# A change to a kernel

A Trainium2 kernel in raw Bass. Each change is traced through the code before it is run; then its result is given, and at the end why.

## The inputs

From the reference program:

~~~python
D_MODEL = 1024
BATCH = 1
SEQ = 1024
DEPTH = 2
HEAD_DIM = 64
POOL_WIDTH = D_MODEL // 4
POOL_WINDOWS = (2, 4, 8, 16)
N_POOL_GROUPS = len(POOL_WINDOWS)
POOL_GC = POOL_WIDTH // N_POOL_GROUPS
ATTN_WIDTH = D_MODEL - POOL_WIDTH
N_ATTN_HEADS = ATTN_WIDTH // HEAD_DIM
DIL_PATTERNS = ((128, 1), (512, 4), (2048, 16))
HEADS_PER_PATTERN = N_ATTN_HEADS // len(DIL_PATTERNS)
ROT_DIM = HEAD_DIM // 4
ROPE_THETA = 500000.0
BLK = 128
D_FF = 4 * D_MODEL
PLE_DIM = 256
EPS = 1e-6
DEPTH_2 = 1
ATT_HEAD_DIM = 64
D_ATT = D_MODEL // 2
N_ATT_HEADS = D_ATT // ATT_HEAD_DIM
D_CONV = D_MODEL // 2
N_CONV_GROUPS = 8
CONV_WIDTH = 31
Q_BLOCK = 128
LN_EPS = 1e-5
GATE_INIT_STD = 0.02
DEEPNORM_ALPHA = (2 * DEPTH_2) ** 0.25
DEEPNORM_BETA = (8 * DEPTH_2) ** -0.25
IN_WIDTHS = (D_ATT, D_ATT, D_ATT, D_ATT, D_CONV, D_CONV, D_CONV, D_MODEL, D_MODEL)
D_IN = sum(IN_WIDTHS)
_first_inputs = second_inputs
_narrow_inputs = second_inputs
_drawn_inputs = setup_inputs
def setup_inputs(seed=0):
    out = dict(first_inputs(seed))
    for name, value in second_inputs(seed + 1).items():
        if name != "x":
            out[name + "_2"] = value
    return out
def setup_inputs(seed=0):
    import zlib
    import numpy as np
    out = dict(_drawn_inputs(seed))
    spreads = {}
    factors = {'norm1': 4.762,
     'pool_scale': 5.034,
     'norm3': 200.0,
     'norm2': 8.0,
     'p': 4.289,
     'w_gate': 6.149,
     'w_ple': 4.282}
    for name, (base, spread) in spreads.items():
        noise = np.random.default_rng([zlib.crc32(name.encode()), seed]).standard_normal(out[name].shape)
        drawn = base * np.exp(spread * noise) if base else spread * noise
        out[name] = __import__('jax').numpy.asarray(drawn.astype(out[name].dtype))
    for name, factor in factors.items():
        out[name] = (out[name] * factor).astype(out[name].dtype)
    return out
~~~

## The kernel

This version passes the check below. Parts that the changes do not touch are left out, as marked.

~~~python
import math
import numpy as np
import concourse.bass as bass
from concourse import mybir
F32 = mybir.dt.float32
F32R = mybir.dt.float32r
I32 = mybir.dt.int32
ALU = mybir.AluOpType
ACT = mybir.ActivationFunctionType
P = 128
KC = 8
S = 1024
# ... lines 13 to 20 left out
PART_A, PART_B, FFN, GATE, PANELS = 20, 28, 36, 100, 108
BLOCKS, UP = 8, 4
UNITS = 6
GROUPS = 3
# ... lines 25 to 73 left out
    return TAKEN * l + 32 * b + i
def ffn_use(b, r, k):
    return 24 * b + (2 * r + up_order(b, r).index(k) if r < UP else 2 * UP + 4 * (r - UP) + k)
def use_drained(l, use):
    b, i = divmod(use, 24)
    if i < 2 * UP:
        return TAKEN * l + 32 * b + i + 1
    j, k = divmod(i - 2 * UP, 4)
    return drain_no(l, b, UP + j, k if b == LAST else (C11, U2, C12, C21)[k]) + 1
HID_SUMS = [(T1, 0), (T1, 1), (T2, 0), (T3, 0), (T4, 0), (T2, 1), (T3, 1), (T4, 1)]
HID_LOWS = [(B11, 0), (T1, 0), (B11, 1), (T1, 1), (B22, 0), (T2, 0), (T3, 0), (B21, 0), (T4, 0),
            (B22, 1), (T2, 1), (T3, 1), (B21, 1), (T4, 1)]
HID_HIGHS = [(B11, 0), (T1, 0), (B11, 1), (T1, 1), (B22, 0), (T2, 0), (T3, 0), (B21, 0), (T4, 0),
             (B22, 1), (T2, 1), (T3, 1), (B21, 1), (T4, 1)]
HID_COPIES = [(T3, 0), (T2, 0), (T3, 1), (T2, 1), (T4, 0), (T4, 1)]
LAST_HIDS = 2 * UP
def last_hid(r, hf):
    return 1 + 2 * (r // 2) + hf
def hid_before(table, l):
    return (len(table) * LAST + (LAST_HIDS if table in (HID_LOWS, HID_HIGHS) else 0)) * l
def hid_no(table, l, b, x, i):
    return hid_before(table, l) + len(table) * b + table.index((x, i))
# ... lines 96 to 106 stand in the diff
        at.setdefault(m, []).append((k, job))
    def put_a(u, *job):
        put(2 * PART_A + u // len(CHUNKS_A), u % len(CHUNKS_A), *job)
    put(3, 4, "stat", 0)
    put(5, 4, "stat", 1)
    for hf in range(2):
        put(UP_AT[hf], 7, "stat2", hf)
        put(GATE_AT + 2 * hf, 7, "stat3", hf)
        for c in range(2):
            put(late_at(1 + 2 * hf, c), 2, "turn_p", c, hf)
    for unit in range(UNITS - 1):
# ... lines 118 to 125 stand in the diff
            put(26 + c, 0 + 4 * hf, "pool", c, hf)
    put(28, 3, "stat_in", 0)
    put(28, 6, "shares", 0)
    for hf in range(2):
        put(30 + 2 * hf, 0, "turn_w", 0, hf)
        put(30 + 2 * hf, 4, "spread", 0, hf, 0)
        put(31 + 2 * hf, 0, "spread", 0, hf, 1)
# ... lines 133 to 140 stand in the diff
        put_a(45 + 14 * hf, "turn_w", 1, hf)
        for g in range(GROUPS):
            put_a(49 + 14 * hf + 3 * g, "spread", 1, hf, g)
    for m in at:
        at[m].sort(key=lambda x: x[0])
    return at
WEAVE = weave()
SIDE_KINDS = ("stat", "turn_v", "pool", "turn_w", "spread", "stat2", "turn_p", "stat3")
SIDE = [job for m in sorted(WEAVE) for _, job in WEAVE[m] if job[0] in SIDE_KINDS]
ROOTS = ("stat", "stat2", "stat3")
SIDE_AT = {job: i for i, job in enumerate(SIDE)}
def side_no(l, *job):
    return l * len(SIDE) + SIDE_AT[job]
HN1_FIRST = 16
POOLED, SHARED0, SHARED1, HN2, HN3, HN1, SOURCES = 0, 4, 10, 16, 32, 48, 64
def source_no(l, kind, i, hf):
    base = HN1_FIRST + l * SOURCES + kind
    if kind in (POOLED, HN2):
        return base + 2 * i + hf
    if kind == HN3:
        return base + HN3_ORDER.index((i, hf))
    if kind in (SHARED0, SHARED1):
# ... lines 163 to 171 left out
    at = HN3_ORDER.index((i, hf)) if kind == Y_HN3 else 2 * i + hf
    return Y_FIRST + l * (Y_ALL - 64) + (kind if kind == Y_HN2 else kind - 64) + at
def y_no(l, kind, i, hf):
    at = HN3_ORDER.index((i, hf)) if kind == Y_HN3 else 2 * i + hf
# ... lines 176 to 189 left out
ROUNDS = [(qb, part, min(HALF, P * (qb + 1) - HALF * part)) for qb in range(8) for part in range(1 + qb // 4)]
# ... lines 191 to 193 left out
    at = {}
# ... lines 195 to 207 left out
        at[m].sort(key=lambda x: x[0])
# ... lines 209 to 240 left out
def has_prev(g, j):
    return (g == 0 and j > 0) or (g == 1 and j % 2 == 1)
def two_blocks(nc, x, p, positions, norm1, w_in, pool_w, pool_scale, w_out, norm2, w_up, w_down,
# ... lines 244 to 247 left out
    SCALE = 64 ** -0.5
# ... lines 249 to 251 left out
    def place(name, shape, dt=F32, at=None):
        size = 4 * int(np.prod(shape[1:]))
        offset = cursor[0] if at is None else at
        if at is None:
            cursor[0] += -(-size // 32) * 32
        return nc.alloc_sbuf_tensor_at(name, shape, dt, offset=offset)
    TILE = 4 * S
# ... lines 259 to 280 left out
    at_spare = cursor[0]
    p_raw = place("p_raw", [P, 4, 256])
    s_half = place("s_half", [P, HALF])
    ident = place("ident", [P, P])
# ... lines 285 to 300 left out
    rope_c = place("rope_c", [P, S], at=at_h)
    rope_s = place("rope_s", [P, S], at=at_h + TILE)
    q_t = [place(f"q_t{i}", [P, S], at=at_h + (2 + 3 * i) * TILE) for i in range(2)]
    k_t = [place(f"k_t{i}", [P, S], at=at_h + (3 + 3 * i) * TILE) for i in range(2)]
    v_t = [place(f"v_t{i}", [P, 8, P], at=at_h + (4 + 3 * i) * TILE) for i in range(2)]
    hx = place("hx", [P, 6, S], at=at_P + 10 * TILE)
    pool_u = place("pool_u", [P, 2, S], at=at_Q)
    pool_lo = place("pool_lo", [P, 2, S], F32R, at=at_Q)
    mix = place("mix", [P, 2, S], at=at_Q + 2 * TILE)
    pool_hi = place("pool_hi", [P, 2, S], F32R, at=at_Q + 2 * TILE)
    attn = [place("attn0", [P, 3, S], at=at_Q + 4 * TILE), place("attn1", [P, 3, S], at=at_Q + 10 * TILE)]
    shared_hi = [place("shared_hi0", [P, 3, S], F32R, at=at_Q + 7 * TILE), place("shared_hi1", [P, 3, S], F32R, at=at_P)]
    shared_lo = [place("shared_lo0", [P, 3, S], F32R, at=at_Q + 4 * TILE), place("shared_lo1", [P, 3, S], F32R, at=at_P + 3 * TILE)]
    swapped_rows = place("swapped_rows", [P, S], at=at_Q + 13 * TILE)
    probs = place("probs", [P, 2, 2, 256], at=at_Q + 14 * TILE)
    rows = place("rows", [P, HALF], F32R, at=at_Q + 15 * TILE)
    rows_hi, rows_lo = rows[0:6, :], rows[32:38, :]
    probs_t = place("probs_t", [P, 2, 2, 256], at=at_ple + 1024)
    assert at_tmp == at_ple + 3072
    v_feat = place("v_feat", [P, S], at=at_sumsq)
    mask_pair = place("mask_pair", [P, P], at=at_spare)
    sel_made = place("sel_made", [P, GROUPS, P], at=at_spare + 512)
# ... lines 323 to 329 stand in the diff
    total = place("total", [P, 8, 2], at=at_spare + 3680)
    weights = place("weights", [P, 8, GROUPS, 2], at=at_spare + 3744)
    hid_hi = [place(f"hid_hi{x}", [P, 2, HALF], F32R, at=at_P + x * TILE) for x in range(7)]
    hid_lo = [place(f"hid_lo{x}", [P, 2, HALF], F32R, at=at_P + (7 + x) * TILE) for x in range(7)]
    hid_sums = [place(f"hid_sums{x}", [P, 2, HALF], at=at_P + (7 + x) * TILE) for x in range(7)]
    w_sums = place("w_sums", [P, 2, KC, P], at=at_w_lo)
    at_row1 = (at_spare, at_P + 14 * TILE)
    at_a22 = (at_P + 15 * TILE + 2048, at_P + 15 * TILE)
    row1_hi = [place(f"row1_hi{i}", [P, 4, P], F32R, at=at_row1[i]) for i in range(2)]
    row1_lo = [place(f"row1_lo{i}", [P, 4, P], F32R, at=at_row1[i] + 2048) for i in range(2)]
    a22_hi = [place(f"a22_hi{i}", [P, 2, P], F32R, at=at_a22[i]) for i in range(2)]
    a22_lo = [place(f"a22_lo{i}", [P, 2, P], F32R, at=at_a22[i] + 1024) for i in range(2)]
    p_turned = place("p_turned", [P, 2, HALF], at=at_P + 12 * TILE)
    p1_copy = place("p1_copy", [P, HALF], at=at_ple + 1024)
    x_raw = place("x_raw", [P, 8, D], at=at_Q + 4 * TILE)
    pos_int = place("pos_int", [P, 8], I32, at=at_Q + 15 * TILE)
    pos = place("pos", [P, 8], at=at_Q + 15 * TILE + 64)
    rate = place("rate", [P, 8], at=at_Q + 15 * TILE + 128)
    ang = place("ang", [P, 64], at=at_Q + 15 * TILE + 512)
    turns = place("turns", [P, 64], at=at_Q + 15 * TILE + 768)
    tables = place("tables", [P, 3, 64], at=at_Q + 15 * TILE + 1024)
    at_rope = at_ple
# ... lines 352 to 360 left out
    assert at_rstd + 4 * TILE <= at_spare + 4096
# ... lines 362 to 385 left out
    side, scores, turned, attend_bank = bank[3], bank[4:6], (bank[6], bank[2]), bank[7]
# ... lines 387 to 392 left out
    stats_d = nc.dram_tensor("stats_scratch", (DEPTH, 2, S, GROUPS, 4), F32, kind="Internal").ap()
# ... lines 394 to 439 left out
    scored = sem("scored")
    probs_turned = sem("probs_turned")
    attended = sem("attended")
# ... lines 443 to 454 left out
    probs_taken = sem("probs_taken")
    attn_taken = sem("attn_taken")
# ... lines 457 to 468 left out
    max_ready = sem("max_ready")
# ... lines 470 to 543 left out
    def half_cols(hf):
        return slice(hf * HALF, hf * HALF + HALF)
# ... lines 546 to 582 left out
    def step_no(l, unit, s):
        return (l * UNITS + unit) * STEPS + s
# ... lines 585 to 589 left out
    def _(sp):
        def load(g):
# ... lines 592 to 594 left out
            if g < ALL:
                l, n = divmod(g, PANELS)
                cols = slice((n - PART_A) % 8 * P, (n - PART_A) % 8 * P + P)
                if n < PART_A:
                    c, group = (n - 2) // 3 // GROUPS, (n - 2) // 3 % GROUPS
                    at = n if n < 2 else 2 + 6 * ((n - 2) % 3) + 2 * group + c
                    src = w_in_d[l][:, :, at * P:at * P + P]
# ... lines 602 to 605 left out
                elif n < FFN:
                    src = w_out_d[l][:, 3:8:2, cols]
                elif n < GATE:
# ... lines 609 to 614 left out
                    src = w_up_d[l][:, :, f:f + P]
                else:
                    src = w_gate_d[l][:, :, (n - GATE) * P:(n - GATE) * P + P]
            else:
                m = g - ALL
                if m < QKV:
                    src, f = w_in2_d, 16 + m // 2 + 4 * (m % 2)
                elif m < Z_ATT:
                    src, f = w_in2_d, (m - QKV) // 3 + 4 * ((m - QKV) % 3)
                elif m < G_ATT:
                    src, f = w_in2_d, 12 + m - Z_ATT
                elif m < Z_CONV:
                    src, f = (w_ap_d, (m - G_ATT) // 2) if m % 2 else (w_in2_d, 28 + (m - G_ATT) // 2)
                elif m < G_CONV:
                    src, f = w_in2_d, 24 + m - Z_CONV
                elif m < W_OUT2:
                    src, f = (w_cp_d, (m - G_CONV) // 2) if m % 2 else (w_in2_d, 36 + (m - G_CONV) // 2)
# ... lines 632 to 636 left out
                src = src[:, :, f * P:(f + 1) * P]
            sp.dma_start(w_raw[:, slot, 0:chunks_of(g)], src).then_inc(raw_loaded[slot], 16)
# ... lines 639 to 652 left out
        def reload(l, k, dst):
            sp.wait_ge(spilled[k], 16 * (l + 1))
            sp.dma_start(dst, h_d[l, k]).then_inc(reloaded[k], 16)
# ... lines 656 to 733 left out
        for dst, src in ((ln_gain, ln_g_2), (ln_shift, ln_b_2)):
            sp.dma_start(dst[:], src.partition_broadcast(P).rearrange("p o d -> p (o d)")).then_inc(ln_loaded, 16)
# ... lines 736 to 743 left out
    def _(pool):
# ... lines 745 to 750 left out
        g.memset(ident[:], 0.0).then_inc(const_step, 1)
        const_settled()
        g.affine_select(out=ident[:], in_=ident[:], compare_op=ALU.not_equal, fill=1.0, base=0, pattern=[[-1, P]], channel_multiplier=1).then_inc(consts_made, 1)
# ... lines 754 to 758 left out
        def split(n):
# ... lines 760 to 769 left out
            for part, ks in enumerate((slice(0, at), slice(at, kc))):
# ... lines 771 to 775 left out
        def split_pair(n):
            slot, nth, buf, raw = n % 2, pair_no(n), pair_no(n) % 2, pair_raw(n)
# ... lines 778 to 790 left out
            g.tensor_tensor(row1_lo[buf][:], raw[:, :, 0:P], row1_hi[buf][:].bitcast(F32), ALU.subtract).then_inc(row1_ready, 1)
            pool.wait_ge(pair_hi, 3 * nth + 2)
            g.tensor_tensor(a22_lo[buf][:], a22, a22_hi[buf][:].bitcast(F32), ALU.subtract).then_inc(w_ready, 1)
# ... lines 794 to 806 left out
        def lower_p(l, c, hf):
            at = (slice(None), 6 + c, half_cols(hf))
# ... lines 809 to 814 left out
        def window(dst, src, w, part=slice(0, P)):
            g.tensor_tensor(dst[part, 0:w], src[part, 0:w], ones[part, 0:w], ALU.mult).then_inc(mix_step, 1)
            mixed()
            g.tensor_tensor(dst[part, w:S], src[part, w:S], src[part, 0:S - w], ALU.add).then_inc(mix_step, 1)
            mixed()
        a, bb = mix[:, 0], mix[:, 1]
        wide, narrow = slice(64, P), slice(0, 64)
# ... lines 822 to 852 left out
        def attention_consts(l):
# ... lines 854 to 861 left out
            blocks = sel_made[:].rearrange("p g (e m) -> p g e m", e=2)
            g.affine_select(out=blocks, in_=blocks, compare_op=ALU.not_equal, fill=1.0, base=0,
                            pattern=[[-2, GROUPS], [-1, 2], [0, 64]], channel_multiplier=1).then_inc(sel_step, 1)
            pool.wait_ge(sel_step, 5 * l + 3)
            g.affine_select(out=blocks, in_=blocks, compare_op=ALU.not_equal, fill=1.0, base=-32,
                            pattern=[[-2, GROUPS], [-1, 2], [0, 64]], channel_multiplier=1).then_inc(sel_step, 1)
            pool.wait_ge(sel_step, 5 * l + 4)
            g.tensor_tensor(sel[:], sel_made[:], one.broadcast_to([P, GROUPS, P]), ALU.mult).then_inc(sel_step, 1)
# ... lines 870 to 904 left out
        def split_part(n, part):
            nonlocal hi_made
            slot, at = n % 2, (chunks_of(n) + 1) // 2
            ks = slice(0, at) if part == 0 else slice(at, chunks_of(n))
# ... lines 909 to 918 left out
        pool.wait_ge(exped, DEPTH * UNITS * STEPS * 2)
# ... lines 920 to 966 left out
        def add_x(c):
# ... lines 968 to 971 left out
            for hf in range(2):
                cols = half_cols(hf)
                dst = x_early[c][hf][:] if c < 4 else x_late[:, c - 4, cols]
                g.tensor_tensor(dst, Q_hi[:, c, cols].bitcast(F32), Q_lo[:, c, cols].bitcast(F32), ALU.add).then_inc(x_added, 1)
# ... lines 976 to 990 left out
    def _(pe):
# ... lines 992 to 1021 left out
            l, before = (no - 1) // len(SIDE), SIDE[(no - 1) % len(SIDE)]
            kind, args = before[0], before[1:]
            if kind in ROOTS:
                pe.wait_ge(rooted, stat_no(l, ROOTS.index(kind), *args) + 1)
            elif kind == "turn_v":
                pe.wait_ge(v_taken, v_no(l, *args) + 1)
            elif kind == "pool":
                pe.wait_ge(source_ready, source_no(l, POOLED, *args) + 1)
            elif kind == "turn_w":
                pe.wait_ge(rows_lo_ready, 2 * (2 * l + args[0]) + args[1] + 1)
            elif kind == "spread":
                pe.wait_ge(shared, 6 * (2 * l + args[0]) + 3 * args[1] + args[2] + 1)
            else:
                pe.wait_ge(p_copied, p_no(l, *args) + 1)
        def sum_features(l, hf, squares_summed, *job):
            side_starts(l, *job)
            pe.wait_ge(summed, squares_summed)
            t.matmul(side, ones[:], sumsq[:, half_cols(hf)], start=True, stop=True).then_inc(side_done, 1)
        def turn_v(l, unit, b):
            side_starts(l, "turn_v", unit, b)
            pe.wait_ge(half_free, half_no(l, 4 + 3 * unit, 1) + 1)
            for j in range(4):
# ... lines 1044 to 1076 stand in the diff
                rows = slice(64 * e, 64 * e + 64)
                mm = t.matmul(scores[e][:, at:at + (j + 1 - first) * P], q_t[buf][rows, j * P:j * P + P],
                              k_t[buf][rows, first * P:(j + 1) * P], start=True, stop=True)
# ... lines 1080 to 1095 stand in the diff
            pe.wait_ge(mix_done, 2 * l + 2)
            pe.wait_ge(pool_bd_loaded, 64 * (l + 1))
            t.matmul(side, pool_bd[:, c], pool_u[:, c, half_cols(hf)], start=True, stop=True).then_inc(side_done, 1)
        def turn_w(l, c, hf):
            side_starts(l, "turn_w", c, hf)
            pe.wait_ge(share_step, 8 * (2 * l + c) + 8)
            for j in range(4):
                mm = t.transpose(side[0:6, j * P:j * P + P], weights[:, 4 * hf + j].rearrange("p g e -> p (g e)"), ident[:])
            mm.then_inc(side_done, 1)
        def spread(l, c, hf, g):
            side_starts(l, "spread", c, hf, g)
            pe.wait_ge(rows_lo_ready, 2 * (2 * l + c) + hf + 1)
            pe.wait_ge(attn_consts, l + 1)
            pe.wait_ge(sel_step, 5 * l + 5)
            t.matmul(side, sel[:, g], rows[:], start=True, stop=True).then_inc(side_done, 1)
        def turn_p(l, c, hf):
            side_starts(l, "turn_p", c, hf)
            pe.wait_ge(p_loaded, 16 * (2 * l + hf + 1))
            for b in range(4):
                mm = t.transpose(side[:, b * P:b * P + P], p_raw[:, b, c * P:c * P + P], ident[:])
            mm.then_inc(side_done, 1)
        def woven(l, m, k):
            for at, job in WEAVE.get(m, ()):
# ... lines 1119 to 1129 left out
                elif kind == "step":
# ... lines 1131 to 1139 left out
        def turn_x(i):
# ... lines 1141 to 1144 left out
            for b in range(4):
                mm = t.transpose(x_banks[i % 2][:, b * P:b * P + P], x_raw[:, 4 * hf + b, k * P:k * P + P], ident[:])
            mm.then_inc(x_turned, 1)
        def half_starts(no):
# ... lines 1149 to 1153 left out
            elif l < DEPTH and m == 2 * PART_B:
                pe.wait_ge(probs_taken, (l + 1) * UNITS * STEPS)
        def half(l, n, hf):
# ... lines 1157 to 1175 left out
        def use_starts(l, use):
            if use >= 5:
                pe.wait_ge(drained, use_drained(l, use - 5))
            elif use < 2:
                pe.wait_ge(probs_taken, (l + 1) * UNITS * STEPS)
                pe.wait_ge(attn_taken, (l + 1) * UNITS * STEPS)
# ... lines 1182 to 1199 left out
        def pair_down(l, b, j):
            r = UP + j
            g = l * PANELS + FFN + 2 * UP * b + r
            slot, nth, buf = g % 2, pair_no(g), pair_no(g) % 2
            sums = {s: (w_hi[:, slot, 2 * i:2 * i + 2], w_lo[:, slot, 2 * i:2 * i + 2]) for i, s in enumerate((S1, S2, S3, S4))}
            parts = {A11: (row1_hi[buf][:, 0:2], row1_lo[buf][:, 0:2]), A12: (row1_hi[buf][:, 2:4], row1_lo[buf][:, 2:4]),
                     A22: (a22_hi[buf][:], a22_lo[buf][:]), **sums}
# ... lines 1207 to 1227 left out
        def plain_pair(l, j):
# ... lines 1229 to 1232 left out
            for k, (e, hf) in enumerate(PLAIN):
                to = use_starts(l, ffn_use(LAST, r, k))
                for i in range(UP):
# ... lines 1236 to 1239 left out
                    x, cols = last_hid(i, hf), slice(e * P, e * P + P)
# ... lines 1241 to 1257 left out
        for l in range(DEPTH):
            for m in range(4):
                half(l, *panel_of(m))
            for n in range(2, FFN):
                for hf in range(2):
                    half(l, n, hf)
# ... lines 1264 to 1272 left out
            for f in range(KC):
                for hf in range(2):
                    half(l, GATE + f, hf)
                    half_ple(l, f, hf)
        def turn_v2(c, b):
# ... lines 1278 to 1282 left out
            for j in range(4):
                at = (4 * b + j) * P
                mm = t.transpose(turn_banks[b][:, j * P:j * P + P], att2[:, c, at:at + P], ident[:])
            mm.then_inc(v2_turned, 1)
        def meet(c, g):
# ... lines 1288 to 1292 left out
            for kb in range(7, 5 - 2 * g, -1):
                at = max(0, 7 - kb - 2 * g) * P
                for e in range(2):
                    rows = slice(64 * e, 64 * e + 64)
# ... lines 1297 to 1299 left out
        def turn_weights(c, r):
            nth, blocks = len(ROUNDS) * c + r, ROUNDS[r][2] // P
# ... lines 1302 to 1304 left out
            for e in range(2):
                if nth:
                    pe.wait_ge(z_taken, 2 * (nth - 1) + e + 1)
                for i in range(blocks):
                    mm = t.transpose(turn_banks[e][:, i * P:i * P + P], weight[:, nth % 2, e, i * P:i * P + P], ident[:])
                mm.then_inc(z_turned, 1)
        def score(c, r):
            nth, buf, (qb, part, n) = len(ROUNDS) * c + r, c % 2, ROUNDS[r]
# ... lines 1313 to 1317 left out
            for e in range(2):
                rows = slice(64 * e, 64 * e + 64)
                mm = t.matmul(score_bank[:, e, 0:n], q2[buf][rows, qb * P:qb * P + P], k2[buf][rows, first:first + n], start=True, stop=True)
# ... lines 1321 to 1385 left out
        def ln_sum(src, n):
            pe.wait_ge(ln_step, n)
            for half in range(2):
                mm = t.matmul(aux[1][:, half * HALF:half * HALF + HALF], ones[:], src[:, half * HALF:half * HALF + HALF], start=True, stop=True)
# ... lines 1390 to 1404 left out
        def turn_x2(nh, t):
# ... lines 1406 to 1411 left out
            for i in range(4):
# ... lines 1413 to 1416 left out
                nc.tensor.matmul(t_out, x_tokens(c, t), ident[:], start=(i == 0), stop=False, is_transpose=True, skip_group_check=True)
# ... lines 1418 to 1444 left out
    def _(act):
# ... lines 1446 to 1474 left out
        def upper(dst, gain, k, hf):
            cols = half_cols(hf)
            a.activation(dst[:, k, cols], h[:, k, cols], ACT.Copy, scale=gain[:, k:k + 1]).then_inc(hi_ready, 1)
        def root(l, hf, *job):
# ... lines 1479 to 1482 left out
            a.activation(rstd[:, cols], side, ACT.Sqrt, scale=1.0 / D, bias=small[:, 0:1]).then_inc(rooted, 1)
# ... lines 1484 to 1503 left out
            act.dma_start(h_d[0, k], h[:, k]).then_inc(spilled[k], 16)
        root(0, 0, "stat", 0)
        for k in range(2):
            square(k, 1, KC + k)
        act.wait_ge(table_step, 8)
        a.activation(tables[:, 0], ang[:], ACT.Sin).then_inc(sin_done, 1)
        act.wait_ge(table_step, 10)
        a.activation(tables[:, 2], turns[:], ACT.Sin).then_inc(sin_done, 1)
        act.wait_ge(sin_done, 1)
        a.activation(tables[:, 1], tables[:, 0], ACT.Copy, scale=-1.0).then_inc(sin_done, 1)
        act.wait_ge(sin_done, 3)
        for i, table in ((0, 0), (1, 1)):
            act.dma_start(rope_d[i].rearrange("f (t c) -> t f c", c=8), tables[:, table].rearrange("t (f c) -> t f c", c=8)).then_inc(tables_stored, 16)
        for k in range(2, KC):
            square(k, 1, KC + k)
            act.dma_start(h_d[0, k], h[:, k]).then_inc(spilled[k], 16)
        root(0, 1, "stat", 1)
        def take_v(l, unit, b):
            act.wait_ge(side_done, side_no(l, "turn_v", unit, b) + 1)
            if unit < 2 and b == 0:
                act.wait_ge(spilled[4 + 3 * unit], 16 * (l + 1))
# ... lines 1525 to 1532 stand in the diff
                dst = in_pattern(dst, 1)[:, j // 2, j % 2]
            else:
                src, dst = src.rearrange("p (r i) -> p r i", r=2), in_pattern(dst, 2)[:, 2 * j:2 * j + 2]
# ... lines 1536 to 1546 stand in the diff
                to = stats_d[l, c]
                if g == 0:
                    act.dma_start(to.rearrange("(j p) g f -> p j g f", p=P)[:, :, 0], row_stat[:, unit]).then_inc(stats_out, 16)
                elif g == 1:
                    act.dma_start(to.rearrange("(n p r) g f -> p r n g f", n=2, r=4)[:, :, :, 1],
                                  row_stat[:, unit].rearrange("p (r n) f -> p r n f", n=2)).then_inc(stats_out, 16)
                else:
                    for q in range(2):
                        act.dma_start(to.rearrange("(i j q) g f -> q i j g f", j=8, q=2)[q][:, :, 2],
# ... lines 1556 to 1565 stand in the diff
            act.wait_ge(gains_loaded, 16 * 8)
            a.activation(pool_hi[:, c, half_cols(hf)], side, ACT.Copy, scale=pool_gain[:, l, c:c + 1]).then_inc(hi_ready, 1)
        def share_exp(l, c):
            act.wait_ge(share_step, 8 * (2 * l + c) + 3)
            a.activation(share[:], share[:], ACT.Exp, scale=SCALE).then_inc(shares_exped, 1)
        def take_rows(l, c, hf):
            act.wait_ge(side_done, side_no(l, "turn_w", c, hf) + 1)
            act.wait_ge(rows_empty, l + 1)
            a.activation(rows_hi, side[0:6, :], ACT.Copy).then_inc(rows_hi_ready, 1)
        def take_shared(l, c, hf, g):
            act.wait_ge(shared, 6 * (2 * l + c) + 3 * hf + g + 1)
            a.activation(shared_hi[c][:, g, half_cols(hf)], attn[c][:, g, half_cols(hf)], ACT.Copy).then_inc(hi_ready, 1)
        def take_p(l, c, hf):
            act.wait_ge(side_done, side_no(l, "turn_p", c, hf) + 1)
            if hf:
                act.wait_ge(p_ready, p_no(l, c, 0) + 1)
            a.activation(p_turned[:, c], side, ACT.Copy).then_inc(p_copied, 1)
            act.wait_ge(p_copied, p_no(l, c, hf) + 1)
            a.activation(P_hi[:, 6 + c, half_cols(hf)], p_turned[:, c], ACT.Copy).then_inc(p_hi_ready, 1)
        def woven(l, m):
            for _, job in WEAVE.get(m, ()):
                kind, args = job[0], job[1:]
# ... lines 1588 to 1592 left out
                elif kind == "step":
# ... lines 1594 to 1639 left out
        def high_weights(l, b, j, part):
            n = l * PANELS + FFN + 2 * UP * b + UP + j
            nth, buf, raw = pair_no(n), pair_no(n) % 2, pair_raw(n)
            if part == 0:
# ... lines 1644 to 1646 left out
                a.activation(row1_hi[buf][:], raw[:, :, 0:P], ACT.Copy).then_inc(pair_hi, 1)
                a.activation(a22_hi[buf][:], raw[:, 2:4, P:], ACT.Copy).then_inc(pair_hi, 1)
# ... lines 1649 to 1709 left out
        def glu_gate(f, hf):
            act.wait_ge(half_free, half2_no(2 * f + 1, hf) + 1)
            a.activation(tmp[:], tmp[:], ACT.Sigmoid, bias=bias2[:, 20 + f:21 + f]).then_inc(glu_gated, 1)
# ... lines 1713 to 1730 left out
        def take_turned(c, r):
            qb, part, n = ROUNDS[r]
            kb, blocks, at_query = 7 - qb + 4 * part, n // P, qb % 2 * P
            for e in range(2):
                act.wait_ge(z_turned, 2 * (len(ROUNDS) * c + r) + e + 1)
                a.activation(weight_t[:, kb:kb + blocks, e, at_query:at_query + P], turn_banks[e][:, 0:n].rearrange("p (b q) -> p b q", b=blocks), ACT.Copy)\
                    .then_inc(z_taken, 1)
        def break_sticks(c, r):
# ... lines 1739 to 1742 left out
            a.activation(fail[:, nth % 2, :, 0:n], score_bank[:, :, 0:n], ACT.Sigmoid, scale=-1.0).then_inc(z_failed, 1)
# ... lines 1744 to 1748 left out
        for m in range(QKV, G_ATT):
            for hf in range(2):
# ... lines 1751 to 1761 left out
                if m >= Z_ATT:
# ... lines 1763 to 1766 left out
                    a.activation(s_half[:], bank[half_bank_no(half2_no(m, hf))], ACT.Sigmoid, bias=bias2[:, 12 + f:13 + f]).then_inc(z_gated, 1)
        raise_weighed(2 * PAIRS - 1)
        def gate(m, col, func, dst=gate2[:]):
# ... lines 1770 to 1772 left out
            a.activation(dst, ring[m % 2][:], func, bias=bias2[:, col:col + 1]).then_inc(slot_free, 1)
# ... lines 1774 to 1776 left out
        def ln_square(k, src, n):
            act.wait_ge(ln_step, n)
            a.activation(aux[1][:], src, ACT.Square).then_inc(ln_squared, 1)
        def ln_deviation(n, width):
            act.wait_ge(ln_summed, n)
            a.activation(rstd[:], aux[1][:], ACT.Sqrt, scale=1.0 / width, bias=small[:, 3:4]).then_inc(ln_root, 1)
# ... lines 1783 to 1790 left out
        for k in range(4):
            act.wait_ge(ln_step, LN_SCALED1 + k)
            a.activation(conv_out[:, k], conv_out[:, k], ACT.Silu, scale=conv_par[:, 1, k:k + 1], bias=conv_par[:, 2, k:k + 1]).then_inc(ln_silued, 1)
# ... lines 1794 to 1798 left out
        def merged_high(k):
            act.wait_ge(merging, k + 1)
            a.activation(merged_hi[:, k], merged[:, k], ACT.Copy, scale=1.0 / ALPHA).then_inc(hi2_ready, 1)
# ... lines 1802 to 1811 left out
        for b in range(8):
            act.wait_ge(y_stat_step, 8 + 4 * b + 2)
            a.activation(deviation[:, b:b + 1], y_mean_var[:, b, 1:2], ACT.Sqrt, bias=small[:, 4:5]).then_inc(y_root, 1)
            act.wait_ge(y_stat_step, 8 + 4 * (b + 1))
            for hf in range(2):
                cols = half_cols(hf)
                a.activation(y_out[:, b, cols], y_banks[b] if hf else y_out[:, b, cols], ACT.Identity, scale=deviation[:, b:b + 1], bias=neg_mean[:, b:b + 1])\
                    .then_inc(y_normed, 1)
    @block.vector
    def _(dve):
# ... lines 1822 to 1848 left out
        def add_square(k, hf, y, no, first=None):
# ... lines 1850 to 1893 left out
        def add_swapped(l, unit, i, hf):
            r, g = rotation(l, unit, i, hf), unit % GROUPS
            dst = half_pattern((q_t, k_t)[i][unit % 2][:], g, hf)
# ... lines 1897 to 1899 left out
            v.tensor_tensor(dst, dst, half_tokens(swapped_rows[:, half_cols(hf)], g), ALU.add).then_inc(rotated, 1)
        def take_qk(l, unit, i, hf):
            no, g, cols = half_no(l, 2 + 3 * unit + i, hf), unit % GROUPS, half_cols(hf)
            if unit < 2 and hf == 0:
                dve.wait_ge(spilled[2 + 3 * unit + i], 16 * (l + 1))
            if unit == 0 and i == 0:
                dve.wait_ge(roped, 4 * l + 2 * hf + 2)
            dve.wait_ge(half_done, no + 1)
            v.tensor_tensor(half_pattern((q_t, k_t)[i][unit % 2][:], g, hf), half_tokens(bank[half_bank_no(no)], g), half_tokens(rope_c[:, cols], g), ALU.mult)\
                .then_inc(scaled, 1)
            if unit and (i or hf):
                add_swapped(l, unit, (2 * i + hf - 1) // 2, (2 * i + hf - 1) % 2)
            v.tensor_tensor(rotation_tile(unit, hf)[:], bank[half_bank_no(no)], rope_s[:, cols], ALU.mult).then_inc(half_free, 1)
            if unit == 0 and (i or hf):
                add_swapped(l, unit, (2 * i + hf - 1) // 2, (2 * i + hf - 1) % 2)
        def take_v(l, unit, hf):
            no, g, cols = half_no(l, 4 + 3 * unit, hf), unit % GROUPS, half_cols(hf)
            if unit and hf == 0:
                dve.wait_ge(side_done, side_no(l, "turn_v", unit - 1, 1) + 1)
            dve.wait_ge(half_done, no + 1)
            v.tensor_tensor(half_pattern(v_feat[:], g, hf), half_tokens(bank[half_bank_no(no)], g), half_tokens(rstd[:, cols], g), ALU.mult).then_inc(half_free, 1)
            if hf:
                add_swapped(l, unit, 1, 1)
# ... lines 1923 to 1943 stand in the diff
            dve.wait_ge(hi_ready, no + 1)
            v.scalar_tensor_tensor(pool_lo[:, c, cols], side, pool_gain[:, l, c:c + 1], pool_hi[:, c, cols].bitcast(F32), ALU.mult, ALU.subtract)\
                .then_inc(source_ready, 1)
        def share_weights(l, c):
            first = 8 * (2 * l + c)
            peak = top[:].rearrange("p j (g e) -> p j g e", g=1).broadcast_to([P, 8, GROUPS, 2])
            inverse = total[:].rearrange("p j (g e) -> p j g e", g=1).broadcast_to([P, 8, GROUPS, 2])
            if c == 0:
                v.memset(rows[:].bitcast(F32), 0.0).then_inc(rows_empty, 1)
            dve.wait_ge(stats_in, 16 * (2 * l + c + 1))
            v.tensor_tensor(top[:], read_back[:, :, 0, 0:2], read_back[:, :, 1, 0:2], ALU.max).then_inc(share_step, 1)
            dve.wait_ge(share_step, first + 1)
            v.tensor_tensor(top[:], top[:], read_back[:, :, 2, 0:2], ALU.max).then_inc(share_step, 1)
            dve.wait_ge(share_step, first + 2)
            v.tensor_tensor(share[:], read_back[:, :, :, 0:2], peak, ALU.subtract).then_inc(share_step, 1)
            dve.wait_ge(shares_exped, 2 * l + c + 1)
            v.tensor_tensor(shared_sum[:], share[:], read_back[:, :, :, 2:4], ALU.mult).then_inc(share_step, 1)
            dve.wait_ge(share_step, first + 4)
            v.tensor_tensor(total[:], shared_sum[:, :, 0], shared_sum[:, :, 1], ALU.add).then_inc(share_step, 1)
            dve.wait_ge(share_step, first + 5)
            v.tensor_tensor(total[:], total[:], shared_sum[:, :, 2], ALU.add).then_inc(share_step, 1)
            dve.wait_ge(share_step, first + 6)
            v.reciprocal(total[:], total[:]).then_inc(share_step, 1)
            dve.wait_ge(share_step, first + 7)
            v.tensor_tensor(weights[:], share[:], inverse, ALU.mult).then_inc(share_step, 1)
        def lower_rows(l, c, hf):
            at = 2 * (2 * l + c) + hf
            dve.wait_ge(rows_hi_ready, at + 1)
            v.tensor_tensor(rows_lo, side[0:6, :], rows_hi.bitcast(F32), ALU.subtract).then_inc(rows_lo_ready, 1)
        def weigh(l, c, hf, g):
            cols, at = half_cols(hf), 6 * (2 * l + c) + 3 * hf + g
            no = source_no(l, SHARED1 if c else SHARED0, g, hf)
            if hf == 0:
                dve.wait_ge(attn_taken, step_no(l, 3 * c + g, STEPS - 1) + 1)
            dve.wait_ge(side_done, side_no(l, "spread", c, hf, g) + 1)
            v.tensor_tensor(attn[c][:, g, cols], side, attn[c][:, g, cols], ALU.mult).then_inc(shared, 1)
            dve.wait_ge(hi_ready, no + 1)
            v.tensor_tensor(shared_lo[c][:, g, cols], attn[c][:, g, cols], shared_hi[c][:, g, cols].bitcast(F32), ALU.subtract)\
                .then_inc(source_ready, 1)
        def woven(l, m):
            for _, job in WEAVE.get(m, ()):
                kind, args = job[0], job[1:]
                if kind == "stat2":
                    invert(l, 1, args[0])
                elif kind == "stat3":
# ... lines 1989 to 1999 stand in the diff
                elif kind == "shares":
                    share_weights(l, *args)
                elif kind == "turn_w":
                    lower_rows(l, *args)
                elif kind == "spread":
                    weigh(l, *args)
        def take_hidden(l, b, r, s, hf):
            y, i, square_bank, other = y_hid(l, b, r, hf), r % 2, squares[y_hid(l, b, r, hf) % 2], squares[1 - y_hid(l, b, r, hf) % 2]
            def low(x):
                return hid_sums[x][:, i]
            def copied(x):
                dve.wait_ge(hid_copied, hid_no(HID_COPIES, l, b, x, i) + 1)
            def lower_of(x, source):
                dve.wait_ge(hid_high, hid_no(HID_HIGHS, l, b, x, i) + 1)
                v.tensor_tensor(hid_lo[x][:, i], source, hid_hi[x][:, i].bitcast(F32), ALU.subtract).then_inc(hid_ready, 1)
            dve.wait_ge(rstd_ready, stat_no(l, 1, hf) + 1)
            dve.wait_ge(prod_done, prod_no(l, b, r, hf) + 1)
            dve.wait_ge(squared, y)
            if r == 0 and s == 0 and b:
                dve.wait_ge(drained, drain_no(l, b, 0, 0))
            v.scalar_tensor_tensor(tmp[:], ffn_banks[ffn_use(b, r, hf) % 5], 0.0, rstd[:, half_cols(hf)], ALU.max, ALU.mult).then_inc(drained, 1)
# ... lines 2021 to 2112 left out
        def add_to(l, n, hf, dst, old):
            no = half_no(l, n, hf)
            dve.wait_ge(half_done, no + 1)
            v.tensor_tensor(dst, bank[half_bank_no(no)], old, ALU.add).then_inc(half_free, 1)
        angles()
        for l in range(DEPTH):
# ... lines 2119 to 2135 left out
            for f in range(KC):
                for hf in range(2):
# ... lines 2138 to 2141 left out
                    dst = h[:, f, cols] if f < 2 else hx[:, f - 2, cols]
                    add_to(l, PART_A + f, hf, dst, dst)
# ... lines 2144 to 2188 left out
        def low_part2(lo, hi, src, source):
            dve.wait_ge(hi2_ready, source + 1)
            v.tensor_tensor(lo, src, hi.bitcast(F32), ALU.subtract).then_inc(source2_ready, 1)
# ... lines 2192 to 2272 left out
        def take_qkv(c, i, hf):
# ... lines 2274 to 2276 left out
            if i == 0:
                v.tensor_scalar(q2[c % 2][:, half_cols(hf)], bank[half_bank_no(no)], bias2[:, c:c + 1], SCALE, ALU.add, ALU.mult).then_inc(half_free, 1)
# ... lines 2279 to 2314 left out
        def branch(m, f, src, source):
            dve.wait_ge(slot_free, m - G_ATT + 1)
            v.tensor_tensor(src[:, f], src[:, f], conv_in[:, f], ALU.mult).then_inc(branched, 1)
            dve.wait_ge(branched, f + 1)
            low_part2(branch_lo[:, f], branch_hi[:, f], src[:, f], source + f)
        at_ln = 0
        def ln_settled(wait=True):
# ... lines 2322 to 2325 left out
        def centre(src, chunks, width, n):
# ... lines 2327 to 2329 left out
            for k in range(chunks):
                v.tensor_tensor(src[:, k], src[:, k], ln_mean[:], ALU.subtract).then_inc(ln_step, 1)
# ... lines 2332 to 2416 left out
def rotary_rates():
    rot, half = 16, 8
    inv = np.float32(500000.0) ** (-np.arange(0, rot, 2, dtype=np.float32) / np.float32(rot))
    r = np.zeros((2, 64), np.float32)
    r[:, 0:half], r[:, half:rot] = -inv, inv
# ... lines 2422 to 2437 left out
~~~

## The check

Each version is built for the chip and then run in the instruction-level simulator with its race detector on. The run must end, and the outputs must be finite and agree with the reference within bounds. A version can fail by a data race, a semaphore race, a deadlock, NaN or inf, wrong values, a read of memory that it has not written, or a refusal by the build. The simulator fills memory that was never written with NaN and refuses most reads of bytes that still belong to an earlier tile.

## Change 1, to the kernel above

~~~diff
--- before.py
+++ after.py
@@ -96,11 +96,22 @@
 def last_hid_no(table, l, r, hf):
     return hid_before(table, l) + len(table) * LAST + 2 * r + hf
 HN3_ORDER = [(2 * j + e, hf) for j in range(UP) for e, hf in PLAIN]
-STEPS, STOPS, LAG = 8, 4, 2
+STEPS, LAG = 8, 2
+def stops_of(unit):
+    return 2 if unit % GROUPS == 2 else 4
 def unit_parts(unit, i):
-    return ((unit - 1, i + STOPS), (unit, i)) if unit and i < LAG else ((unit, i),)
-def pair_of(i):
-    return 2 * i, 2 * i + 1
+    return ((unit - 1, i + stops_of(unit - 1)), (unit, i)) if unit and i < LAG else ((unit, i),)
+def blocks_of(unit, i):
+    n = STEPS // stops_of(unit)
+    return range(n * i, n * i + n)
+def first_of_stop(unit, j):
+    return j % (STEPS // stops_of(unit)) == 0
+def last_of_stop(unit, j):
+    return j | (STEPS // stops_of(unit) - 1)
+def buffer_of(unit, j):
+    return (j // 2 % 2, j % 2 * P) if stops_of(unit) == 2 else (j % 2, 0)
+def score_at(unit, j):
+    return j % 4 * P if stops_of(unit) == 2 else j % 2 * 256
 def weave():
     at = {}
     def put(m, k, *job):
@@ -118,8 +129,8 @@
         m0 = 2 * (2 + 3 * (unit + 1))
         put(m0, 1, "turn_v", unit, 0)
         put(m0, 4, "turn_v", unit, 1)
-        for i in range(STOPS):
-            k = 11 + 10 * i
+        for i in range(stops_of(unit)):
+            k = 11 + 40 // stops_of(unit) * i
             put(m0 + k // KC, k % KC, "step", unit, i)
     for c in range(2):
         for hf in range(2):
@@ -133,8 +144,8 @@
         put(31 + 2 * hf, 4, "spread", 0, hf, 2)
     put_a(1, "turn_v", 5, 0)
     put_a(4, "turn_v", 5, 1)
-    for i in range(STOPS + LAG):
-        put_a(8 + 7 * i, "step", 5, i)
+    for i in range(stops_of(5) + LAG):
+        put_a(8 + 8 * i, "step", 5, i)
     put_a(36, "stat_in", 1)
     put_a(41, "shares", 1)
     for hf in range(2):
@@ -323,7 +334,7 @@
     sel = place("sel", [P, GROUPS, P], F32R, at=at_spare + 512)
     row_stat = place("row_stat", [P, UNITS, 8, 4], at=at_spare + 2048)
     read_back = place("read_back", [P, 8, GROUPS, 4], at=at_spare + 2816)
-    neg_max = place("neg_max", [P, 2, 2], at=at_spare + 3200)
+    neg_max = place("neg_max", [P, 4, 2], at=at_spare + 3200)
     top = place("top", [P, 8, 2], at=at_spare + 3232)
     share = place("share", [P, 8, GROUPS, 2], at=at_spare + 3296)
     shared_sum = place("shared_sum", [P, 8, GROUPS, 2], at=at_spare + 3488)
@@ -1044,33 +1055,36 @@
                 mm = t.transpose(side[:, j * P:j * P + P], v_feat[:, (4 * b + j) * P:(4 * b + j) * P + P], ident[:])
             mm.then_inc(side_done, 1)
         def turn_probs(l, unit, j):
-            g, no = unit % GROUPS, step_no(l, unit, j)
+            g, no, (buf, at) = unit % GROUPS, step_no(l, unit, j), buffer_of(unit, j)
             pe.wait_ge(exped, 2 * no + 2)
-            if no >= 2:
+            if stops_of(unit) == 4 and no >= 2:
                 pe.wait_ge(probs_taken, no - 1)
+            elif first_of_stop(unit, j):
+                pe.wait_ge(probs_taken, no)
             for e in range(2):
                 for b in range(2 if has_prev(g, j) else 1):
-                    mm = t.transpose(turned[j % 2][:, 256 * e + b * P:256 * e + b * P + P], probs[:, j % 2, e, b * P:b * P + P], ident[:])
+                    mm = t.transpose(turned[buf][:, 256 * e + at + b * P:256 * e + at + b * P + P], probs[:, buf, e, at + b * P:at + b * P + P], ident[:])
             mm.then_inc(probs_turned, 1)
         def attend(l, unit, j):
-            g, buf, no, cols = unit % GROUPS, unit % 2, step_no(l, unit, j), slice(j % 2 * P, j % 2 * P + P)
+            g, buf, no, (half, at) = unit % GROUPS, unit % 2, step_no(l, unit, j), buffer_of(unit, j)
+            cols = slice(j % 4 * P, j % 4 * P + P)
             pe.wait_ge(probs_taken, no + 1)
-            if no and j % 2 == 0:
+            if no and first_of_stop(unit, j):
                 pe.wait_ge(attn_taken, no)
             blocks = (j - 1, j) if has_prev(g, j) else (j,)
             for e in range(2):
                 rows = slice(64 * e, 64 * e + 64)
                 for b, jj in enumerate(blocks):
                     mm = t.matmul(attend_bank[rows, cols], v_t[buf][:, jj, rows],
-                                  probs_t[:, j % 2, e, b * P:b * P + P], start=(b == 0), stop=(b == len(blocks) - 1))
+                                  probs_t[:, half, e, at + b * P:at + b * P + P], start=(b == 0), stop=(b == len(blocks) - 1))
             mm.then_inc(attended, 1)
         def score_block(l, unit, j):
-            g, buf, no, at = unit % GROUPS, unit % 2, step_no(l, unit, j), j % 2 * 256
+            g, buf, no, at = unit % GROUPS, unit % 2, step_no(l, unit, j), score_at(unit, j)
             if j == 0:
                 pe.wait_ge(rotated, l * ROTATIONS + 4 * unit + 4)
                 if unit == 0:
                     pe.wait_ge(summed, sum_no(l, Y_HN2, 0, 0))
-            if no and j % 2 == 0:
+            if no and first_of_stop(unit, j):
                 pe.wait_ge(masked, 2 * no)
             first = j - 1 if has_prev(g, j) else j
             for e in range(2):
@@ -1080,16 +1094,16 @@
             mm.then_inc(scored, 1)
         def attention_stop(l, parts):
             for unit, i in parts:
-                if 1 <= i <= STOPS:
-                    for j in pair_of(i - 1):
+                if 1 <= i <= stops_of(unit):
+                    for j in blocks_of(unit, i - 1):
                         turn_probs(l, unit, j)
             for unit, i in parts:
                 if i >= 2:
-                    for j in pair_of(i - 2):
+                    for j in blocks_of(unit, i - 2):
                         attend(l, unit, j)
             for unit, i in parts:
-                if i < STOPS:
-                    for j in pair_of(i):
+                if i < stops_of(unit):
+                    for j in blocks_of(unit, i):
                         score_block(l, unit, j)
         def mix_channels(l, c, hf):
             side_starts(l, "pool", c, hf)
@@ -1525,8 +1539,8 @@
             a.activation(v_t[unit % 2][:, 4 * b:4 * b + 4].rearrange("p j c -> p (j c)"), side, ACT.Copy).then_inc(v_taken, 1)
         def take_attended(l, unit, j):
             c, g = divmod(unit, GROUPS)
-            act.wait_ge(attended, step_no(l, unit, j | 1) + 1)
-            src, dst = attend_bank[:, j % 2 * P:j % 2 * P + P], attn[c][:, g]
+            act.wait_ge(attended, step_no(l, unit, last_of_stop(unit, j)) + 1)
+            src, dst = attend_bank[:, j % 4 * P:j % 4 * P + P], attn[c][:, g]
             if g == 0:
                 dst = dst[:, j * P:j * P + P]
             elif g == 1:
@@ -1536,11 +1550,11 @@
             a.activation(dst, src, ACT.Copy).then_inc(attn_taken, 1)
         def exp_block(l, unit, j):
             c, g = divmod(unit, GROUPS)
-            n = 2 * P if has_prev(g, j) else P
+            n, (buf, at) = 2 * P if has_prev(g, j) else P, buffer_of(unit, j)
             act.wait_ge(max_ready, step_no(l, unit, j) + 1)
             for e in range(2):
-                x_ = probs[:, j % 2, e, 0:n]
-                a.activation(x_, x_, ACT.Exp, scale=SCALE, bias=neg_max[:, j % 2, e:e + 1],
+                x_ = probs[:, buf, e, at:at + n]
+                a.activation(x_, x_, ACT.Exp, scale=SCALE, bias=neg_max[:, j % 4, e:e + 1],
                              accum_out=row_stat[:, unit, j, 2 + e:3 + e]).then_inc(exped, 1)
             if j == STEPS - 1:
                 act.wait_ge(exped, 2 * step_no(l, unit, j) + 2)
@@ -1556,10 +1570,10 @@
                                       row_stat[64 * q:64 * q + 64, unit]).then_inc(stats_out, 16)
         def attention_stop(l, unit, i):
             if i >= 2:
-                for j in pair_of(i - 2):
+                for j in blocks_of(unit, i - 2):
                     take_attended(l, unit, j)
-            if i < STOPS:
-                for j in pair_of(i):
+            if i < stops_of(unit):
+                for j in blocks_of(unit, i):
                     exp_block(l, unit, j)
         def take_pool(l, c, hf):
             act.wait_ge(side_done, side_no(l, "pool", c, hf) + 1)
@@ -1923,21 +1937,28 @@
         def take_probs(l, unit, j):
             n = 2 * P if has_prev(unit % GROUPS, j) else P
             no = step_no(l, unit, j)
+            if stops_of(unit) == 2:
+                if j % 2 == 0:
+                    dve.wait_ge(probs_turned, no + 2)
+                    if no >= 4:
+                        dve.wait_ge(attended, no - 2)
+                    v.tensor_copy(probs_t[:, j // 2 % 2].rearrange("p e k -> p (e k)"), turned[j // 2 % 2]).then_inc(probs_taken, 2)
+                return
             dve.wait_ge(probs_turned, no + 1)
             if no >= 2:
                 dve.wait_ge(attended, no - 1)
             v.tensor_copy(probs_t[:, j % 2, :, 0:n], turned[j % 2].rearrange("p (e k) -> p e k", e=2)[:, :, 0:n]).then_inc(probs_taken, 1)
         def take_scores(l, unit, s):
-            g, at = unit % GROUPS, step_no(l, unit, s)
+            g, at, col, (buf, half) = unit % GROUPS, step_no(l, unit, s), score_at(unit, s), buffer_of(unit, s)
             n = 2 * P if has_prev(g, s) else P
             m = mask[:].rearrange("p b k -> p (b k)")[:, 2 * P - n:2 * P] if g < 2 else mask_pair[:]
             dve.wait_ge(attn_consts, l + 1)
-            dve.wait_ge(scored, step_no(l, unit, s | 1) + 1)
+            dve.wait_ge(scored, step_no(l, unit, last_of_stop(unit, s)) + 1)
             for e in range(2):
-                v.tensor_tensor_reduce(out=probs[:, s % 2, e, 0:n], in0=scores[e][:, s % 2 * 256:s % 2 * 256 + n], in1=m, scale=1.0, scalar=-3.0e38,
+                v.tensor_tensor_reduce(out=probs[:, buf, e, half:half + n], in0=scores[e][:, col:col + n], in1=m, scale=1.0, scalar=-3.0e38,
                                        op0=ALU.add, op1=ALU.max, accum_out=row_stat[:, unit, s, e:e + 1]).then_inc(masked, 1)
             dve.wait_ge(masked, 2 * at + 2)
-            v.tensor_scalar(neg_max[:, s % 2], row_stat[:, unit, s, 0:2], -SCALE, None, ALU.mult).then_inc(max_ready, 1)
+            v.tensor_scalar(neg_max[:, s % 4], row_stat[:, unit, s, 0:2], -SCALE, None, ALU.mult).then_inc(max_ready, 1)
         def lower_pool(l, c, hf):
             no, cols = source_no(l, POOLED, c, hf), half_cols(hf)
             dve.wait_ge(gains_loaded, 16 * 8)
@@ -1989,11 +2010,11 @@
                     invert(l, 2, args[0])
                 elif kind == "step":
                     for unit, i in unit_parts(*args):
-                        if 1 <= i <= STOPS:
-                            for j in pair_of(i - 1):
+                        if 1 <= i <= stops_of(unit):
+                            for j in blocks_of(unit, i - 1):
                                 take_probs(l, unit, j)
-                        if i < STOPS:
-                            for j in pair_of(i):
+                        if i < stops_of(unit):
+                            for j in blocks_of(unit, i):
                                 take_scores(l, unit, j)
                 elif kind == "pool":
                     lower_pool(l, *args)
~~~

### Trace

1. Hunks in order.
   - Helpers: `STOPS`/`pair_of` become `stops_of`, `blocks_of`, `first_of_stop`, `last_of_stop`, `buffer_of` and `score_at`. Units 2 and 5 get two stops of four blocks.
   - `weave`: positions of the "step" jobs, `11 + 40 // stops * i` and `put_a(8 + 8 * i, ...)`.
   - `neg_max` grows from [P,2,2] to [P,4,2].
   - PE: `turn_probs` (banks `turned`, buffer `probs`, waits on `probs_taken`), `attend` (`attend_bank`, `probs_t`, `attn_taken`), `score_block` (`scores`, `masked`) and the stop loops.
   - ACT: `take_attended`, `exp_block`, stop loops.
   - DVE: `take_probs` (one copy per pair, `probs_taken` +2, wait on `attended`), `take_scores`, stop loops.

2. Space of `neg_max`. It takes 4*2*4 = 32 bytes at `at_spare + 3200`, so it ends at 3232, exactly where `top` starts. No overlap.

3. Stop schedule. `unit_parts(2, 0)` is (1,4),(2,0), and `unit_parts(2, 1)` is (1,5),(2,1). `unit_parts(3, 0)` is (2,2),(3,0), and `unit_parts(3, 1)` is (2,3),(3,1).
   - With `stops_of(2) == 2`, (2,2) turns blocks 4..7 and attends 0..3, and (2,3) attends 4..7. Each block is scored, turned and attended once.
   - Unit 5 runs i = 0..3 at 8, 16, 24, 32, all before "stat_in" at 36. Complete.

4. Scores and masks. For g = 2, `has_prev` is false, so n = 128.
   - `score_at` gives 0, 128, 256, 384 within one 512-column bank per e.
   - PE waits `masked >= 2 * no` at j = 0 and j = 4, so every earlier block has been read. DVE waits `scored` up to `last_of_stop` = `j | 3`, so DVE does not read the bank during a PE write to it.
   - At j = 0 of unit 3, `masked >= 2 * no` covers all of unit 2. Closed by those two waits.

5. `probs` and `neg_max` overwritten early? For unit 2, blocks 0..3 use (buf, at) = (0,0), (0,128), (1,0), (1,128).
   - At stop (2,0), DVE first runs `take_probs` for unit 1 blocks 6 and 7, waiting `probs_turned` for both. Then `take_scores(2, 0..3)` writes `probs`. The turned count implies `exped`, so the earlier readers of `probs` and `neg_max[:, j % 4]` have finished.
   - At (2,1), `take_probs(2, j)` for j = 0 and 2 waits `probs_turned` up to block 3 before blocks 4..7 are written. Closed.

6. `turned` banks. Let B be the first step number of unit 2 (16 in layer 0).
   - `turn_probs(2, 0)` waits `probs_taken >= B`, so unit 1 has been copied out. Blocks 0 and 1 fill bank `turned[0]` at columns 0, 128 and 256, 384. Blocks 2 and 3 fill `turned[1]`.
   - DVE copies `turned[0]` after `probs_turned >= B + 2`; PE then writes only the other bank. All 512 copied columns are written.
   - At j = 4, `probs_taken >= B + 4` means both pairs have been copied.
   - In unit 3, j = 0 waits B + 7; with increments of 2 that is met only at B + 8. Four increments of 2 give 8 per unit, so later `probs_taken` totals are unchanged. At `no` = 0 the new `elif` waits for 0, which is already met. Closed.

7. `attend_bank`. Columns are now `j % 4 * P` in every unit. PE waits `attn_taken >= no` at the first block of a stop, and ACT waits `attended` through the stop's last block. PE writes and ACT reads of the bank do not overlap. The groups are finished one after another, so a `start` in the same bank interrupts no open sum.

8. `probs_t`: is the old content read before the pair copy overwrites it? The line is `if no >= 4: dve.wait_ge(attended, no - 2)`, then a `tensor_copy` to `probs_t[:, j // 2 % 2]`.
   - Unit 2, j = 4 (number B+4), buffer 0: the last readers are blocks j = 0, 1, numbers B and B+1. The wait is `attended >= B + 2`. Exact.
   - Unit 2, j = 2 (number B+2), buffer 1: the last reader is unit 1 block 7, number B-1. The wait is `attended >= B`. Covered.
   - Unit 2, j = 0 (number B), buffer 0: the previous user is unit 1, which alternates buffers per block, so block 6 (number B-2) sits in `probs_t[:, 0]`. Its attend makes `attended` equal B-1. The wait is only `attended >= B - 2`, satisfied once block 5 (number B-3) is attended. Block 6's read is not covered.

9. Does another edge order that read before the copy? PE's order at step (2,1), parts (1,5),(2,1), is `turn_probs(2, 0..3)`, then `attend(1, 6)`, `attend(1, 7)`, then `score_block(2, 4..7)`.
   - In numbers for layer 0: B = 16, and unit 1 blocks 6 and 7 are numbers 14 and 15. At step (2,0), PE attended blocks 4 and 5 of unit 1, so `attended` is 14. DVE's wait at j = 0 is `attended >= 14`, already met.
   - Its other wait is `probs_turned >= 18`, met when PE completes the transposes of blocks 0 and 1 of unit 2, both issued before `attend(1, 6)`.
   - DVE may then overwrite all of `probs_t[:, 0]` while PE still has the transposes of blocks 2 and 3 to do. `attend(1, 6)` then reads `probs_t[:, 0, e, 0:P]` as its moving operand.
   - DVE's program order before this copy holds nothing later on PE than those transposes: `probs_turned >= 18` does not imply that `attend(1, 6)` has run.

10. Does the reverse order hold, with the copy always before the read? `attend(1, 6)` waits `probs_taken >= 15` and `attn_taken >= 14`. The first was met by unit 1's own copies, and neither needs the new pair copy. Neither direction is ordered. The Trainium skill's overview of the architecture says engines run in parallel and synchronize only through semaphores, so the two accesses race. When the copy comes first, unit 1 block 6 is attended with unit 2's probabilities, which also corrupts values. Unit 5 after unit 4 (again g = 1 before g = 2) repeats it, and so does layer 1.

11. The opposite transition. For unit 3, j = 0 (number C = B + 8), buffer 0 was last read by unit 2 blocks 4 and 5, numbers C-4 and C-3, and the wait `attended >= C - 1` covers them. For j = 1, buffer 1 was last read by blocks 6 and 7, and `attended >= C` covers all of unit 2. PE reaches `attend(2, 4..7)` after `turn_probs(3, 0..1)`, which needs `probs_taken >= C` and the `exped` counts of those two blocks, none of them behind these copies, so no cycle arises.

12. Deadlock at unit 2's second stop. PE at (3,0) turns blocks 4..7 needing `probs_taken >= B + 4`, given by DVE at (2,1), then attends 0..3. DVE's copy at j = 4 needs `attended >= B + 2`, which follows without needing that copy. No cycle.

13. Weighing. The four-block layout is sound for `scores`, `turned`, `probs`, `neg_max` and `attend_bank`, and the counts agree. The fault is the pair copy's `attended >= no - 2` at the first block of units 2 and 5, one short of the per-block layout's last reader of `probs_t[:, 0]`. The missing edge exists on every schedule, so the race detector should report DVE's write against PE's read before any output comparison. Wrong values would be only a consequence. The forecast is a data race on `probs_t`.

Verdict before the run: it fails with a data race (chance of passing: 4 in 100).

### Result

The version failed with a data race.

~~~text
RaceCondition: Single-core race (core 0)
WRITE(probs_t_102) without proper synchronization with prior op READ(probs_t_102) which is PE instruction #865, but this WRITE is only synchronized with PE instructions through #860.
Prior Instruction I-5365 :  PE Matmult wait:S[attn_taken]>=14 out=[dt.float32@aux1_set+768:[[1024, 64], [1, 128]]] in=[dt.float32@probs_t_102_set:[[1024, 128], [1, 128]], dt.float32@v_t1_87_set+768:[[1024, 128], [1, 64]]] start_tensor_calc=True stop_tensor_calc=True tile_size=(128, 64) tile_position=(0, 0) 
Current Instruction I-24980 : DVE TensorCopy out=[dt.float32@probs_t_102_set:[[1024, 128], [1, 512]]] in=[dt.float32@aux1_set:[[1024, 128], [1, 512]]]  update:S[probs_taken]+=2
~~~

## Trying a fix

Step 8 found the missing cover and steps 9 and 10 the missing order. The message's read, PE #865 with `attn_taken` >= 14, is `attend(1, 6)`; its write is the 512-column DVE copy adding 2 to `probs_taken`. Coverage ends at #860; four transposes of blocks 2 and 3 separate it from #865.

~~~diff
--- before.py
+++ after.py
@@ -1942,5 +1942,5 @@
                     dve.wait_ge(probs_turned, no + 2)
                     if no >= 4:
-                        dve.wait_ge(attended, no - 2)
+                        dve.wait_ge(attended, no - (2 if j else 1))
                     v.tensor_copy(probs_t[:, j // 2 % 2].rearrange("p e k -> p (e k)"), turned[j // 2 % 2]).then_inc(probs_taken, 2)
                 return
~~~

At j = 0 the copy now waits for block 6 of the preceding four-stop unit, in units 2 and 5 and both layers. PE reaches that attend without needing the copy, so no cycle arises. Asking `no - 1` at j = 6 as well would deadlock: it needs `attend(2, 4)`, queued behind `turn_probs(3, 1)`, which needs that copy. Later pairs therefore keep `no - 2`. The remaining risk is a hidden fault in left-out lines, which seems small. Chance of passing: 89 in 100.

The patched version passed the check.

The run confirms that one stricter wait at `j == 0` closes the race, and no second fault or deadlock showed; the patched version was not run on a chip. It cures the fault and asks for no order beyond the missing one. It gives up the overlap of that first pair copy with the attend of the earlier unit's block 6, which was the unsafe one, and with the transposes of blocks 2 and 3, which PE runs before that attend. The printed lines show no other place to mend.

## Why change 1 failed

A buffer may be overwritten only when every read of its old content is ordered before the write; where a wait for a count is to give that order, the count must include or imply the last reader, taken from the layout that the reader used. The rule comes from the Trainium skill's architecture overview: engines run in parallel, and unsynchronized access to the same memory is a hazard. Before the change, `attended >= no - 1` was exact for per-block alternation. A chip is exposed too, since the copy may overwrite probabilities before PE reads them (not run).

The trace in hindsight. Steps 8 and 9 decided it, and they hold: the first covers the count that falls one short, the second shows that no other edge stands in for it. Step 10 holds as well and makes it a race rather than a fixed order. The absence of a cycle in steps 11 and 12 is supported by the patched version, which passed with a stricter wait at that one copy.

To carry over. When one user of a shared buffer changes how it lays out or alternates its parts, check at each transition between two layouts that the last reader, taken from the old layout, is ordered before the new write, and recompute the waits that are meant to give that order.
